# Chunked delta-rule recurrence and indexed sparse latent attention with shared projections

A Trainium2 kernel in Tile, and a series of changes to it. Each change is traced through the code, then its result is given.

phase_as projects the input with split high and low F32R matmuls, stores the pieces to DRAM, and lets the picker score key blocks and write a selection mask per query block, with an exact second pass behind a runtime flag. phase_r walks T in 16 steps of two 64-row chunks: it scales keys by cumulative decays, inverts small triangular blocks on GpSimd, and carries a state that alternates between the two SB tiles. phase_t computes scores against a latent key cache, adds the mask, takes a softmax with its maximum, and multiplies by the latent values. Tagged pools bound the SBUF and PSUM buffers, and data dependences between tile accesses order the engines, with a few manual dependences that fix the place of matmuls sharing a PSUM bank.

## The inputs

The reference program's inputs, by name, type and shape:

~~~text
x: float32 [1, 2048, 1024]
norm_g: float32 [1, 1024]
w_in: float32 [1, 1024, 3076]
mu_shift: float32 [1, 1600]
w0: float32 [1, 512]
w_up: float32 [1, 32, 512]
a0: float32 [1, 512]
a_up: float32 [1, 32, 512]
k_k: float32 [1, 8, 64]
k_a: float32 [1, 8, 64]
r_k: float32 [1, 8, 64]
gn_g: float32 [1, 8, 64]
gn_b: float32 [1, 8, 64]
q_norm_g: float32 [1, 256]
kv_norm_g: float32 [1, 128]
w_uq: float32 [1, 256, 512]
w_uk: float32 [1, 8, 128, 64]
w_uv: float32 [1, 8, 128, 64]
w_qidx: float32 [1, 256, 256]
kidx_g: float32 [1, 64]
kidx_b: float32 [1, 64]
w_out: float32 [1, 1024, 1024]
final_g: float32 [1024]
~~~

## The kernel

This version passes the check below. Parts that the changes do not touch are left out, as marked.

~~~python
from contextlib import ExitStack, contextmanager
import concourse.bass as bass
import concourse.tile as tile
from concourse import mybir
from concourse._compat import with_exitstack
F32 = mybir.dt.float32
F32R = mybir.dt.float32r
BF16 = mybir.dt.bfloat16
I32 = mybir.dt.int32
U16 = mybir.dt.uint16
F16 = mybir.dt.float16
AF = mybir.ActivationFunctionType
OP = mybir.AluOpType
AX = mybir.AxisListType
PSUM = bass.MemoryType.PSUM
T = 2048
D = 1024
NB = 16
NG = 4
KD = 8
HD = 64
NP = 4
TOPK = 256.0
BIG = 2.0 ** 100
STEPS = 12
LOW = -3.0e38
DEC = 0.6065306597126334
C_R, C_K, C_V, C_WD, C_GR, C_QD, C_KV, C_KI, C_WI, C_GA = (
    0, 512, 1024, 1536, 1600, 2112, 2368, 2496, 2560, 2564)
@with_exitstack
def kernel_body(ctx: ExitStack, tc: tile.TileContext, x, norm_g, w_in, mu_shift, w0, w_up, a0, a_up,
# ... lines 32 to 34 left out
    V, S, G, PE = nc.vector, nc.scalar, nc.gpsimd, nc.tensor
    dma = nc.sync.dma_start
    uid = [0]
    def nm(s):
        uid[0] += 1
        return f"{s}_{uid[0]}"
    consts = ctx.enter_context(tc.tile_pool(name="consts", bufs=1))
    def const(shape, dt, name):
        return consts.tile(shape, dt, name=name, tag=name)
    def dram(shape, dt, name):
        return tc.dram_tile(shape, dt, name=name)
# ... lines 46 to 56 left out
    def on_act(b):
        return b % 2 == 0
# ... lines 59 to 72 left out
    def colvec(ap, n, name):
        t = const([128, n], F32, name)
        dma(t, ap.rearrange("(n p) -> p n", p=128))
        return t
# ... lines 77 to 102 left out
    def rpow(out_ap, in_ap):
        G.tensor_tensor(out_ap, in_ap, mhalf[:in_ap.shape[0], :in_ap.shape[-1]], op=OP.pow)
    def f32(ap):
        return ap.bitcast(F32)
    @contextmanager
    def later():
        old = tc.cur_priority
        tc.cur_priority = old + 1000000
        yield
        tc.cur_priority = old
    def pools(stack, name, side):
        return (stack.enter_context(tc.tile_pool(name=name, bufs=1, side=side, reuse_waits="tile")),
                stack.enter_context(tc.tile_pool(name=name + "p", bufs=1, side=side, space=PSUM, reuse_waits="tile")))
# ... lines 116 to 133 left out
    with tc.tile_pool(name="pB", bufs=1) as pb, tc.tile_pool(name="pBp", bufs=1, space=PSUM) as pbp:
        any_bad = pb.tile([128, 1], F32, name="any_bad", tag="any_bad")
        V.tensor_reduce(any_bad, bad, axis=AX.X, op=OP.max)
        rows = pbp.tile([1, 1], F32, name="rows", tag="rows")
        PE.matmul(rows, any_bad, ones1, start=True, stop=True)
        flag = pb.tile([1, 1], I32, name="flag", tag="flag")
        V.tensor_scalar(flag, rows, 0.5, None, op0=OP.is_gt)
        redo = nc.values_load(flag, min_val=0, max_val=1)
        with tc.If(redo > 0):
            again(env)
    if dbg:
        for n in dbg:
            v = locals().get(n)
            for i, t in enumerate(v if isinstance(v, list) else [v]):
                if t is None:
                    continue
                if t.dtype == F32R:
                    t = f32(t)
                o = nc.dram_tensor(f"dbg_{n}_{i}", list(t.shape), t.dtype, kind="ExternalOutput").ap()
                dma(o, t)
class NS:
    def __init__(self, d):
        self.__dict__.update(d)
def picker(e, tls, KI, wi_a, wi_s, fast):
    tc, dma, V, S, G, PE, f32, nm = e.tc, e.dma, e.V, e.S, e.G, e.PE, e.f32, e.nm
    wqh = tls([128, 2, 4, 2, 64], F32R, "wqh")
    wql = tls([128, 2, 4, 2, 64], F32R, "wql")
    cmask = tls([128, 128], F32, "cmask")
    def setup_s():
        wq = tls([128, 512], F32, "rl", 2).rearrange("p (k c) -> p k c", k=2)
        dma(wq, e.w_qidx[0].rearrange("(k p) c -> p k c", p=128))
        for k in range(2):
            src = wq[:, k].rearrange("p (h d) -> p h d", h=4)
            for d in range(2):
                S.activation(wqh[:, k, :, d], src, AF.Copy)
                V.tensor_tensor(wql[:, k, :, d], src, f32(wqh)[:, k, :, d], op=OP.subtract)
        V.memset(cmask, -LOW)
        G.affine_select(cmask, cmask, pattern=[[-1, 128]], base=0, channel_multiplier=1,
                        compare_op=OP.is_ge, fill=LOW)
        for b in range(2):
            mk = tls([128, T], BF16, "mk", 2)
            if b:
                V.memset(mk[:, 0:128], 0.0)
            V.tensor_scalar(mk[:, b * 128:(b + 1) * 128], cmask, 0.0, -BIG, op0=OP.is_lt, op1=OP.mult)
            dma(e.d_mask[b], mk[:, :(b + 1) * 128])
    def queries(j):
        cq = []
        for i in range(2):
            c = tls([128, 2, 256], F32R, f"cq{i}")
            G.dma_start(c, e.d_cq[i][:, :, j * 256:(j + 1) * 256])
            cq.append(c)
        qh = tls([128, 4, 256], F32R, "qh")
        ql = tls([128, 4, 256], F32R, "ql")
        for hp in range(2):
            pq = e.pss.tile([128, 2, 256], F32, name=nm("lg"), tag="lg", bufs=2)
            for h in range(2):
                for k in range(2):
                    wh = wqh[:, k, 2 * hp + h].rearrange("p a b -> p (a b)")
                    wl = wql[:, k, 2 * hp + h].rearrange("p a b -> p (a b)")
                    PE.matmul(pq[:, h], wh, cq[0][:, k], start=k == 0, stop=False)
                    PE.matmul(pq[:, h], wh, cq[1][:, k], start=False, stop=False)
                    PE.matmul(pq[:, h], wl, cq[0][:, k], start=False, stop=k == 1)
            sl = slice(2 * hp, 2 * hp + 2)
            S.activation(qh[:, sl], pq, AF.Copy)
            V.tensor_tensor(ql[:, sl], pq, f32(qh)[:, sl], op=OP.subtract)
        return qh, ql
    def scores(b, qh, ql):
        n = (b + 1) * 128
        xs = tls([128, T], F32, "xs", 2)
        q0 = (b % 2) * 128
        for c0 in range(0, n, 512):
            w = min(512, n - c0)
            wp = max(w, 256)
            for h in range(4):
                lg = e.pss.tile([128, 512], F32, name=nm("lg"), tag="lg", bufs=2)
                PE.matmul(lg[:, :wp], qh[:, h, q0:q0 + 128], KI[:, c0:c0 + wp], start=True, stop=False)
                PE.matmul(lg[:, :wp], ql[:, h, q0:q0 + 128], KI[:, c0:c0 + wp], start=False, stop=True)
                rl = tls([128, 512], F32, "rl", 2)
                S.activation(rl[:, :w], lg[:, :w], AF.Relu, scale=wi_a[:, b, h:h + 1])
                o = xs[:, c0:c0 + w]
                if h == 0:
                    V.tensor_scalar(o, rl[:, :w], wi_s[:, b, 0:1], 0.0, op0=OP.mult, op1=OP.add)
                else:
                    V.scalar_tensor_tensor(o, rl[:, :w], wi_s[:, b, h:h + 1], o, op0=OP.mult, op1=OP.add)
        V.tensor_tensor(xs[:, n - 128:n], xs[:, n - 128:n], cmask, op=OP.min)
        return xs
    if fast:
        halves = tls([128, STEPS + 1], F32, "halves")
        iota8 = tls([128, 8], F32, "iota8")
        powers = tls([128, 3], F32, "powers")
    def setup_fast():
        for i in range(STEPS + 1):
            V.memset(halves[:, i:i + 1], 0.5 ** (i + 1))
        V.memset(powers[:, 0:1], -1.0)
        V.memset(powers[:, 1:3], -2.0 / 3.0)
        for i in range(8):
            V.memset(iota8[:, i:i + 1], i + 1.0)
    def quick(b, xs, on_act):
        n = (b + 1) * 128
        TE = G if on_act else V
        x16 = tls([128, T], F16, "x16", 2)
        mk = tls([128, T], BF16, "mk", 2)
        eq = tls([128, T], BF16, "eq", 1)
        xm = tls([128, T], F32, "xm", 1)
        st = tls([128, 64], F32, "st", 3)
        def col(i, w=1):
            return st[:, i:i + w]
        vm = tls([128, 256], F32, "vm", 1)
        k = n // 256
        V.tensor_reduce(vm, xs[:, :k * 256].rearrange("p (c w) -> p w c", w=256), axis=AX.X, op=OP.max)
        if n % 256:
            V.tensor_tensor(vm[:, :128], vm[:, :128], xs[:, k * 256:n], op=OP.max)
        V.tensor_reduce(col(0), vm, axis=AX.X, op=OP.min)
        V.tensor_reduce(col(1), vm, axis=AX.X, op=OP.max)
        sg = -1.0 if on_act else 1.0
        G.tensor_scalar(col(2, 2), col(0, 2), -1.0, None, op0=OP.mult)
        for i in range(2):
            G.tensor_scalar(col(4 + i), col(i), col(2 + i), None, op0=OP.max)
        G.tensor_scalar(col(8), col(4), col(5), 1e-30, op0=OP.max, op1=OP.max)
        G.tensor_tensor(col(9), col(8), powers[:, 0:1], op=OP.pow)
        S.activation(x16[:, :n - 128], xs[:, :n - 128], AF.Copy, scale=col(9))
        V.tensor_scalar(x16[:, n - 128:n], xs[:, n - 128:n], col(9), -2.0, op0=OP.mult, op1=OP.max)
        G.tensor_scalar(col(4, 2), col(4, 2), col(9), 1e-30, op0=OP.mult, op1=OP.max)
        G.tensor_tensor(col(6, 2), col(4, 2), powers[:, 1:3], op=OP.pow)
        G.tensor_scalar(col(4, 2), col(2, 2) if on_act else col(0, 2), col(9), None, op0=OP.mult)
        G.tensor_tensor(col(4, 2), col(4, 2), col(6, 2), op=OP.mult)
        G.tensor_scalar(col(8), col(5), col(4), sg * 5e-3, op0=OP.subtract, op1=OP.add)
# ... lines 261 to 295 left out
        dma(e.d_mask[b], mk[:, :n])
    def exact(b, xs, on_act):
        n = (b + 1) * 128
        top = tls([128, T], U16, "top", 2)
# ... lines 300 to 311 left out
        def col(i):
            return st[:, i:i + 1]
# ... lines 314 to 330 left out
        def rejected(cnt0, thr, res):
            c = st[:, cnt0:cnt0 + 16]
            if on_act:
                V.tensor_scalar(c, c, float(n), 0.5, op0=OP.add, op1=OP.mult)
            V.scalar_tensor_tensor(c, c, thr, c, op0=OP.is_lt, op1=OP.mult)
            V.tensor_reduce(col(res), c, axis=AX.X, op=OP.max)
# ... lines 337 to 368 left out
        dma(e.d_mask[b], mk[:, :n])
    def choose(js):
        for j in js:
            qh, ql = queries(j)
            for b in (2 * j, 2 * j + 1):
                xs = scores(b, qh, ql)
                with e.later():
                    (quick if fast else exact)(b, xs, e.on_act(b))
                yield
    def setup():
        setup_s()
        if fast:
            setup_fast()
    return setup, choose
def again(env):
    e = NS(env)
    with ExitStack() as st:
        e.ps_, e.pss = e.pools(st, "pS", "left")
        def tls(shape, dt, tag, bufs=1):
            return e.ps_.tile(shape, dt, name=e.nm(tag), tag=tag, bufs=bufs)
        KI = tls([128, T], F32R, "KI")
# ... lines 390 to 402 left out
def phase_as(env):
# ... lines 404 to 407 left out
    def tl(shape, dt, tag, bufs=1):
        return pa.tile(shape, dt, name=nm(tag), tag=tag, bufs=bufs)
    def pst(shape, tag, bufs=1):
        return ps.tile(shape, F32, name=nm(tag), tag=tag, bufs=bufs)
    def t2(dt=F32):
        return tl([128, 512], dt, "t2", 6)
    def tls(shape, dt, tag, bufs=1):
        return e.ps_.tile(shape, dt, name=nm(tag), tag=tag, bufs=bufs)
    gb = tl([128, D], F32, "gb")
    dma(gb, bass.AP(tensor=e.norm_g.tensor, offset=e.norm_g.offset, ap=[[0, 128], [1, D]]))
    KI = tls([128, T], F32R, "KI")
    wi = tls([128, 2, NB, 4], F32, "wi")
    wi_a, wi_s = wi[:, 0], wi[:, 1]
    setup_s, choose = picker(e, tls, KI, wi_a, wi_s, True)
    carry = tl([128, 13], F32, "carry")
    V.memset(carry, 0.0)
    w2s = tl([128, 2, 512], F32R, "w2s")
    def lora_weights():
        raw = tl([128, KD, 128], F32, "wraw", 1).rearrange("p a b -> p (a b)").rearrange("p (a b) -> p a b", a=2)
        V.memset(raw, 0.0)
        for s in (0, 64):
            dma(raw[s:s + 32, 0, :], e.w_up[0])
            dma(raw[s + 32:s + 64, 1, :], e.a_up[0])
        S.activation(w2s, raw, AF.Copy)
        V.tensor_tensor(w2s[64:128], raw[64:128], f32(w2s)[64:128], op=OP.subtract)
    def load_w(cols, pad=False):
        raw = tl([128, KD, 128], F32, "wraw", 1)
        src = e.w_in[0].rearrange("(k p) c -> p k c", p=128)
        if pad:
            G.memset(raw, 0.0)
        for t0, s0, w in cols:
            dma(raw[:, :, t0:t0 + w], src[:, :, s0:s0 + w])
        wh = tl([128, KD, 128], F32R, "wh", 3)
        wl = tl([128, KD, 128], F32R, "wl", 3)
        S.activation(wh, raw, AF.Copy)
        V.tensor_tensor(wl, raw, f32(wh), op=OP.subtract)
        return wh, wl
    XH, XL = {}, {}
# ... lines 446 to 469 left out
    def x_again(g):
        XH[g] = tl([128, KD, 512], F32R, "xh", 2)
        XL[g] = tl([128, KD, 512], F32R, "xl", 2)
        G.dma_start(XH[g], e.d_x[g - 2][0])
        G.dma_start(XL[g], e.d_x[g - 2][1])
    def proj(w, g):
        wh, wl = w
        pm = pst([128, 512], "pm", 3)
        for k in range(KD):
            PE.matmul(pm, wh[:, k], XH[g][:, k], start=k == 0, stop=False)
            PE.matmul(pm, wh[:, k], XL[g][:, k], start=False, stop=False)
            PE.matmul(pm, wl[:, k], XH[g][:, k], start=False, stop=k == KD - 1)
        return pm
    def shift(pm, blk, mu, om):
        m1 = tl([128, 513], F32, "m1", 1)
        G.tensor_copy(m1[:, 0:1], carry[:, blk:blk + 1])
        S.activation(m1[:, 1:513], pm, AF.Copy, scale=mu)
        xs = t2()
        V.scalar_tensor_tensor(xs, pm, om, m1[:, 0:512], op0=OP.mult, op1=OP.add)
        G.tensor_copy(carry[:, blk:blk + 1], m1[:, 512:513])
        return xs
    def row_rsqrt(sqs, ncol, scale, eps, floor=None):
        sm = pst([128, 512], "sm", 1)
        rhs = e.ones1 if ncol == 1 else e.ones2
# ... lines 494 to 506 left out
    def row_spread(rs, ncol):
        pb = pst([128, 512], "tr", 2)
        w = 128 // ncol
        if ncol == 2:
            rx = t2()
            V.tensor_copy(rx.rearrange("p (a b) -> p a b", b=w), rs[:, :8, None].to_broadcast([128, 8, w]))
        for tb in range(4):
            src = rs[:, tb:tb + 1].to_broadcast([128, 128]) if ncol == 1 else rx[:, tb * 128:tb * 128 + 128]
            PE.transpose(pb[:, tb * 128:(tb + 1) * 128], src, ident)
        return pb
    def split_store(t, dst, sl):
        h = t2(F32R)
        l = t2(F32R)
        S.activation(h, t, AF.Copy)
        V.tensor_tensor(l, t, f32(h), op=OP.subtract)
        dma(dst[0][sl], f32(h))
        dma(dst[1][sl], f32(l))
    def index_proj(g, ws):
        t = t2()
        S.activation(t[0:68], proj(ws[0], g)[0:68], AF.Copy)
        qr, sqs = [], []
        for j in range(2):
            pm = proj(ws[1 + j], g)
            qr.append(t2())
            S.activation(qr[j], pm, AF.Copy)
        return t, qr
    def index_group(g, t, qr):
# ... lines 534 to 568 left out
        for j in range(2):
            V.scalar_tensor_tensor(qr[j], qr[j], e.qgc[:, j:j + 1], pb, op0=OP.mult, op1=OP.mult)
            split_store(qr[j], e.d_cq, (slice(None), j, slice(g * 512, g * 512 + 512)))
    def lora(pm, g):
        xs = shift(pm, 12, e.mu_w, e.om_w)
        for r0 in (0, 64):
# ... lines 575 to 579 left out
        def part(p, which, bias, dst):
            def finish():
                pl = pst([128, 512], "tr", 2)
                sl = slice(p * 128, p * 128 + 128)
                PE.matmul(pl, w2s[:, which, sl], wh, start=True, stop=False)
                PE.matmul(pl, w2s[:, which, sl], wl, start=False, stop=True)
                at = t2()
                S.activation(at, pl, AF.Sigmoid, bias=bias[:, p:p + 1])
                dma(dst[p][:, g * 512:g * 512 + 512], at)
            return finish
# ... lines 590 to 619 left out
            def finish():
                pb = row_spread(rs, 2)
                kk = t2()
                V.scalar_tensor_tensor(kk, ks, e.kkc[:, p:p + 1], pb, op0=OP.mult, op1=OP.mult)
                dma(e.d_kk[p][:, gsl], kk)
            return finish
        return job
    def shifted(p, blk, dst):
        def job(pm, g):
            xs = shift(pm, blk + p, e.mu_r[:, blk + p:blk + p + 1], e.om_r[:, blk + p:blk + p + 1])
            dma(dst[p][:, g * 512:g * 512 + 512], xs)
        return job
    def gate(p, dst):
        def job(pm, g):
            sg = t2()
            S.activation(sg, pm, AF.Silu)
            dma(dst[p][:, g * 512:g * 512 + 512], sg)
        return job
    jobs = dict(kv=([(0, C_KV, 128)], latent), lora=([(0, C_WD, 64), (64, C_WD, 64)], lora))
    for p in range(NP):
        c = p * 128
        jobs.update({f"r{p}": ([(0, C_R + c, 128)], shifted(p, 0, e.d_r)), f"gr{p}": ([(0, C_GR + c, 128)], gate(p, e.d_gr)),
                     f"k{p}": ([(0, C_K + c, 128)], keys(p)), f"v{p}": ([(0, C_V + c, 128)], shifted(p, 8, e.d_v)),
                     f"ga{p}": ([(0, C_GA + c, 128)], gate(p, e.d_ga))})
    def visit(gs, rounds, nxt=()):
        late = []
        for i, names in enumerate(rounds):
            some = [(load_w(jobs[n][0]), jobs[n][1]) for n in names.split()]
            for gi, g in enumerate(gs):
                for w, job in some:
                    pm = proj(w, g)
                    for _ in range(2):
                        if late:
                            late.pop(0)()
                    f = job(pm, g)
                    if f:
                        late += f if isinstance(f, list) else [f]
                if i == len(rounds) - 1:
                    while late:
                        late.pop(0)()
                    if nxt:
                        x_again(nxt[gi])
            yield
    def index_weights():
        ws = [load_w([(0, C_KI, 64), (64, C_WI, 4)], pad=True)]
        if not hasattr(e, "kig"):
            e.__dict__.update(e.vectors())
            env.update(e.__dict__)
        return ws + [load_w([(0, C_QD + j * 128, 128)]) for j in range(2)]
    def mix(*gens):
        while next(gens[0], gens) is not gens:
            for x in gens[1:]:
                next(x, None)
    order = (2, 3, 0, 1)
    x_group(2)
# ... lines 675 to 678 left out
            x_group(order[i + 1])
        index_group(g, t, qr)
    lora_weights()
    dma(e.d_ki, f32(KI))
    dma(e.d_wi, wi)
    setup_s()
    shares = choose(range(7, 0, -1))
    for _ in range(2):
        next(shares)
    mix(visit((0, 1), ["r0 gr0 k0", "lora v0 ga0", "kv r1", "gr1 k1", "v1 ga1", "r2 gr2", "k2 v2", "ga2 r3", "gr3 k3",
                       "v3 ga3"], (2, 3)), shares)
    mix(visit((2, 3), ["r0 gr0 k0", "lora v0 ga0", "kv r1", "gr1 k1", "v1 ga1", "r2 gr2", "k2 v2", "ga2 r3", "gr3 k3",
                       "v3 ga3"]), shares)
    for _ in shares:
        pass
def phase_r(env):
    e = NS(env)
    nc, tc, pa, ps, dma, V, S, G, PE, f32, rpow, nm, ident = (
        e.nc, e.tc, e.pr, e.psr, e.dma, e.V, e.S, e.G, e.PE, e.f32, e.rpow, e.nm, e.ident)
    C = 64
    NC = 4
    W = 2 * C
    NU = 2 * NC
    HALF = (slice(0, 64), slice(64, 128))
    ORDER = mybir.DependencyInfo(mybir.DependencyClass.NoSync, mybir.DependencyReason.DATA)
    def tl(shape, dt, tag, bufs=1):
        return pa.tile(shape, dt, name=nm(tag), tag=tag, bufs=bufs)
    def pst(shape, tag, bufs=1):
        return ps.tile(shape, F32, name=nm(tag), tag=tag, bufs=bufs)
    restart = tl([128, NC, C], F32, "restart")
    V.memset(restart, 1.0)
    V.memset(restart[:, :, 0:1], 0.0)
    mask = tl([128, 2, 2, C], F32, "mask")
    V.memset(mask, 1.0)
    for i in range(2):
        V.memset(mask[HALF[i], i, 0], -1.0)
        for hs in HALF:
            for m, op in ((0, OP.is_gt), (1, OP.is_ge)):
                G.affine_select(mask[hs, i, m], mask[hs, i, m], pattern=[[1, C]], base=0, channel_multiplier=-1,
                                compare_op=op, fill=0.0)
    hsum = tl([128, 2, 64], F32, "hsum")
    V.memset(hsum, 0.0)
    for h in range(2):
        V.memset(hsum[HALF[h], h], 1.0)
    SB = []
    for j in range(2):
        SB.append(tl([128, 2, 2, 2, 64], F32, f"S{j}"))
        G.memset(SB[j], 0.0)
    fl = lambda t: t.rearrange("p a b -> p (a b)")
    def prep(tq, i, eC):
        sl = slice(tq * W, tq * W + W)
        u = NS(dict(ps=(i, 2 + i), sl=sl, i=i))
        ld = tl([128, 5, NC, C], F32, "ld", 2)
        u.vt = tl([128, 2, C + W], F32, "vt", 2)
        for g, p in enumerate(u.ps):
            dma(ld[:, :, 2 * g:2 * g + 2].rearrange("p i a b -> p i (a b)"), e.d_rw[p][:, :, sl])
            if tq:
                dma(u.vt[:, g], e.d_v[p][:, tq * W - C:tq * W + W])
            else:
                dma(u.vt[:, g, C:], e.d_v[p][:, sl])
        if not tq:
            G.memset(u.vt[:, :, 0:C], 0.0)
        sw, kk, a, r, k = (ld[:, n] for n in range(5))
        u.r = r
        half = [slice(2 * g, 2 * g + 2) for g in range(2)]
        L = tl([128, NC, C], F32, "L")
        V.tensor_tensor_scan(fl(L), fl(restart), fl(sw), 0.0, OP.mult, OP.add)
        eL = tl([128, NC, C + 1], F32, "eL")
        G.memset(eL[:, :, 0:1], 1.0)
        S.activation(eL[:, :, 1:], L, AF.Exp, scale=-DEC)
        S.activation(L, L, AF.Exp, scale=DEC)
        u.eC = eC[:, i]
        G.tensor_copy(u.eC, eL[:, :, C])
        u.X = tl([128, NC, 2, C], F32, "X", 4)
        u.BK = tl([128, NC, 2, C], F32, "BK", 2)
        bp, kp = u.BK[:, :, i], u.BK[:, :, 1 - i]
        G.tensor_tensor(bp, kk, a, op=OP.mult)
        for p, hf in zip(u.ps, half):
            V.tensor_scalar(a[:, hf], a[:, hf], e.kac[:, p:p + 1], e.oka[:, p:p + 1], op0=OP.mult, op1=OP.add)
        V.tensor_tensor(k, k, a, op=OP.mult)
        V.tensor_tensor(kp, k, L, op=OP.mult)
        G.tensor_tensor(bp, bp, L, op=OP.mult)
        V.tensor_tensor(u.X[:, :, 0], kk, eL[:, :, 0:C], op=OP.mult)
        V.tensor_tensor(u.X[:, :, 1], r, eL[:, :, 1:], op=OP.mult)
        u.E = tl([128, 2, NC, 2 * C], F32, "E", 4)
        mk = mask[:, i].rearrange("p a b -> p (a b)")[:, None, :].to_broadcast([128, NC, 2 * C])
        for h in range(2):
            pe = pst([128, NC, 2 * C], "rp", 1)
            for c in range(NC):
                PE.matmul(pe[:, c], u.BK[HALF[h], c].rearrange("p a b -> p (a b)"),
                          u.X[HALF[h], c].rearrange("p a b -> p (a b)"), start=True, stop=True)
            V.tensor_tensor(u.E[:, h], pe, mk, op=OP.mult)
        for p, hf in zip(u.ps, half):
            V.scalar_tensor_tensor(r[:, hf], r[:, hf], e.rkc[:, p:p + 1], k[:, hf], op0=OP.mult, op1=OP.mult)
        return u
    def prep2(u):
        pb = pst([128, 2, W], "rp", 1)
        PE.matmul(fl(pb), fl(hsum), fl(u.r), start=True, stop=True)
        u.bv = tl([128, 2, W], F32, "bv", 4)
        V.tensor_tensor(u.bv, pb, u.vt[:, :, C:], op=OP.mult)
        u.BT = tl([128, NC, 128], F32, "BT", 4)
        u.SV = tl([128, NC, 128], F32, "SV", 4)
        G.memset(u.SV[HALF[u.i]], 0.0)
        bk = u.BK.rearrange("p c a b -> p c (a b)")
        G.tensor_tensor(bk, bk, u.eC[:, :, None].to_broadcast([128, NC, 2 * C]), op=OP.mult)
        pt = pst([128, NC, 128], "rp", 1)
        for c in range(NC):
            PE.transpose(pt[:, c], u.BK[:, c].rearrange("p a b -> p (a b)"), ident)
        S.activation(u.BT, pt, AF.Copy)
        pt = pst([128, NC, 128], "rp", 1)
        for c in range(NC):
            g, o = divmod(c, 2)
            if u.i:
                PE.transpose(pt[0:64, c], u.vt[:, g, (o + 1) * C:(o + 2) * C], ident)
            else:
                PE.transpose(pt[:, c], u.vt[:, g, o * C:o * C + 128], ident)
        hs = HALF[1 - u.i]
        S.activation(u.SV[hs], pt[hs], AF.Copy)
    def inverse(us):
        du = e.dram([2, 2, NU, 32, 32], F32, nm("du"))
        dx = e.dram([2, 2, NU, 32, 32], F32, nm("dx"))
        A = tl([128, 32, 32], F32, "A")
        for i, u in enumerate(us):
            for k in range(2):
                ps_ = slice(64 * i + k * 32, 64 * i + k * 32 + 32)
                dma(du[k, i].rearrange("u s t -> s u t"),
                    u.E[ps_, :, :, k * 32:k * 32 + 32].rearrange("s h c t -> s (h c) t"))
        for j in range(4):
            dma(A[32 * j:32 * j + 32], du.rearrange("k i u s t -> (k i u) s t"))
        Xr = tl([128, 8, 32], F32, "Xr")
        G.memset(Xr, 0.0)
        for j in range(4):
            G.memset(Xr.rearrange("p i t -> p (i t)")[32 * j:32 * j + 32, j:256:36], 1.0)
        tmp = tl([128, 8, 32], F32, "Xtmp")
        for s in range(31):
            m, w = s // 4 + 1, 31 - s
            G.tensor_tensor(tmp[:, :m, :w], Xr[:, :m, s:s + 1].to_broadcast([128, m, w]),
                            A[:, s:s + 1, s + 1:].to_broadcast([128, m, w]), op=OP.mult)
            G.tensor_tensor(Xr[:, :m, s + 1:], Xr[:, :m, s + 1:], tmp[:, :m, :w], op=OP.add)
        dv = dx.rearrange("k i u (r j) t -> j (k i u) r t", j=4)
        for j in range(4):
            dma(dv[j], Xr[32 * j:32 * j + 32])
        TT = tl([128, NU, 64], F32, "TT", 2)
        for i in range(2):
            G.memset(TT[64 * i + 32:64 * i + 64, :, 0:32], 0.0)
            for k in range(2):
                dma(TT[64 * i + 32 * k:64 * i + 32 * k + 32, :, k * 32:k * 32 + 32],
                    dx[k, i].rearrange("u s t -> s u t"))
        return TT
    def merge(us, TT):
        XT = tl([128, NU, 32], F32, "XT")
        pm = tl([128, NU, 32], F32, "pm")
        pp = pst([128, NU, 32], "ch", 1)
        q = [slice(32 * n, 32 * n + 32) for n in range(4)]
        for i, u in enumerate(us):
            V.transpose(XT[q[2 * i]], TT[q[2 * i], :, 0:32])
            for v in range(NU):
                PE.matmul(pp[q[2 * i + 1], v], u.E[q[2 * i], v // NC, v % NC, 32:64], XT[q[2 * i], v],
                          start=True, stop=True)
            S.activation(pm[q[2 * i + 1]], pp[q[2 * i + 1]], AF.Copy)
        pq = pst([128, NU, 32], "ch", 1)
        for i, u in enumerate(us):
            for v in range(NU):
                PE.matmul(pq[q[2 * i], v], pm[q[2 * i + 1], v], TT[q[2 * i + 1], v, 32:64], start=True, stop=True)
            S.activation(TT[q[2 * i], :, 32:64], pq[q[2 * i]], AF.Copy)
    def chain(us, TT, eC, y, n, o):
        j = (2 * n + o) % 2
        S0, S1 = SB[j], SB[1 - j]
        slots = [(i, g, h) for g in range(2) for h in range(2) for i in range(2)]
        def read(plane, tag):
            pr = pst([128, 2, 128], tag, 1)
            first = {}
            for g, i in ((0, 0), (0, 1), (1, 0), (1, 1)):
                m = PE.matmul(pr[HALF[i], g], us[i].X[:, 2 * g + o, plane], fl(S0[:, i, g]),
                              start=i not in first, stop=False, skip_group_check=True)
                if i in first:
                    tc.add_manual_dep(m.ins, first[i].ins.name, ORDER, reason="first of its half")
                else:
                    first[i] = m
            for i, g, h in slots:
                m = PE.matmul(pr[HALF[i], g, HALF[h]], us[i].E[:, h, 2 * g + o, plane * C:plane * C + C],
                              us[i].SV[:, 2 * g + o, HALF[h]], start=False, stop=True, skip_group_check=True)
                tc.add_manual_dep(m.ins, first[i].ins.name, ORDER, reason="first of its half")
            return pr
        R = tl([128, 2, 128], F32, "R")
        V.tensor_copy(R, read(0, "ch"))
        SP = tl([128, 2, 2, 64], F32, "SP")
        for h in range(2):
            V.tensor_tensor(SP[HALF[h]], S0[HALF[h], :, :, h],
                            eC[HALF[h]].rearrange("p i (g o) -> p i g o", o=2)[:, :, :, o:o + 1].to_broadcast([64, 2, 2, 64]),
                            op=OP.mult)
        pz = pst([128, 2, 128], "ch", 1)
        for i, g, h in slots:
            PE.matmul(pz[HALF[i], g, HALF[h]], TT[HALF[i], h * NC + 2 * g + o], R[HALF[i], g, HALF[h]],
                      start=True, stop=True)
        for i, u in enumerate(us):
            S.activation(u.SV[HALF[i], o::2], pz[HALF[i]], AF.Copy, scale=-1.0)
        pS = pst([128, 2, 2, 64], "ch", 1)
        for i, g, h in slots:
            PE.matmul(pS[HALF[h], i, g], us[i].BT[:, 2 * g + o, HALF[h]], us[i].SV[:, 2 * g + o, HALF[h]],
                      start=True, stop=True)
        for h in range(2):
            V.tensor_tensor(S1[HALF[h], :, :, h], pS[HALF[h]], SP[HALF[h]], op=OP.add)
        S.activation(y[:, o::2], read(1, "py"), AF.Copy)
    def tail(us, y):
        yv = y.rearrange("t c (h i) -> t (c h) i", h=2)
        st = tl([128, 3, NU], F32, "gst", 2)
        V.tensor_reduce(st[:, 0], yv, axis=AX.X, op=OP.add)
        V.tensor_scalar(st[:, 0], st[:, 0], 1.0 / 64, None, op0=OP.mult)
        bc = lambda a: a[:, :, None].to_broadcast([128, NU, 64])
        V.tensor_tensor(yv, yv, bc(st[:, 0]), op=OP.subtract)
        sq = tl([128, NU, 64], F32, "ysq")
        S.activation(sq, yv, AF.Square)
        V.tensor_reduce(st[:, 1], sq, axis=AX.X, op=OP.add)
        V.tensor_scalar(st[:, 1], st[:, 1], 1.0 / 64, 64e-5, op0=OP.mult, op1=OP.add)
        rpow(st[:, 2], st[:, 1])
        V.tensor_tensor(yv, yv, bc(st[:, 2]), op=OP.mult)
        pt = pst([128, NC, 2, C], "py", 1)
        for c in range(NC):
            PE.transpose(pt[:, c].rearrange("p a b -> p (a b)"), y[:, c], ident)
        for i, u in enumerate(us):
            yo = tl([128, 2, W], F32, "yo", 1)
            gr = tl([128, 2, W], F32, "gr")
            for g, p in enumerate(u.ps):
                dma(gr[:, g], e.d_gr[p][:, u.sl])
                S.activation(yo[:, g].rearrange("p (a b) -> p a b", a=2), pt[:, 2 * g:2 * g + 2, i], AF.Identity,
                             scale=e.gng[:, p:p + 1], bias=e.gnb[:, p:p + 1])
            G.tensor_tensor(yo, yo, u.bv, op=OP.add)
            G.tensor_tensor(yo, yo, gr, op=OP.mult)
            for g, p in enumerate(u.ps):
                dma(e.d_y[p][:, u.sl], yo[:, g])
    def prepare(n):
        eC = tl([128, 2, NC], F32, "eC", 2)
        us = [prep(n, i, eC) for i in range(2)]
        TT = inverse(us)
        for u in us:
            prep2(u)
        return us, TT, eC
    N = T // W
    nxt = prepare(0)
    for n in range(N):
        us, TT, eC = nxt
        merge(us, TT)
        if n + 1 < N:
            nxt = prepare(n + 1)
        y = tl([128, NC, 128], F32, "y", 2)
        for o in range(2):
            chain(us, TT, eC, y, n, o)
        with e.later():
            tail(us, y)
def phase_t(env):
    e = NS(env)
    nc, tc, pa, ps, dma, V, S, G, PE, f32, rpow, nm, ident = (
        e.nc, e.tc, e.pa, e.ps, e.dma, e.V, e.S, e.G, e.PE, e.f32, e.rpow, e.nm, e.ident)
    QB = 2
    W = QB * 128
    def tl(shape, dt, tag, bufs=1):
        return pa.tile(shape, dt, name=nm(tag), tag=tag, bufs=bufs)
    def pst(shape, tag, bufs=1):
        return ps.tile(shape, F32, name=nm(tag), tag=tag, bufs=bufs)
    ckT = [tl([128, T], F32R, f"ckT{i}") for i in range(2)]
    ck = [tl([128, NB, 128], F32R, f"ck{i}") for i in range(2)]
    for i in range(2):
        G.dma_start(ckT[i], e.d_ckT[i])
        G.dma_start(ck[i], e.d_ck[i])
    tr = lambda: tl([128, 512], F32, "sc", 10)
    wuk = tr().rearrange("p (h d) -> p h d", h=8)
    dma(wuk, e.w_uk[0].rearrange("h r d -> r h d"))
    wuq = [tr() for k in range(2)]
    for k in range(2):
        dma(wuq[k], e.w_uq[0, k * 128:k * 128 + 128, :])
# ... lines 950 to 964 left out
    for k in range(2):
        for h in range(2):
            hs = slice(h * 64, h * 64 + 64)
            pt = pst([128, 4, 128], "tr", 2)
            for p in range(NP):
                PE.matmul(pt[:, p], uqT[k][hs, p], ukT[hs, p], start=True, stop=True)
            S.activation(wch[:, k, h::2], pt, AF.Copy)
            V.tensor_tensor(wcl[:, k, h::2], pt, f32(wch)[:, k, h::2], op=OP.subtract)
# ... lines 973 to 980 left out
    V.memset(sel0, 1.0)
    G.affine_select(sel0, sel0, pattern=[[2, 2], [1, 2], [0, 64]], base=0, channel_multiplier=-1,
                    compare_op=OP.is_equal, fill=0.0)
    sel = tl([4, 128], F32R, "sel")
    V.tensor_tensor(sel.rearrange("p (a b) -> p a b", a=2), sel0[:, 0], sel0[:, 1], op=OP.add)
    cqs, mks = {}, {}
    def group(g):
        gsl = slice(g * W, g * W + W)
        cqs[g] = []
        for i in range(2):
            c = tl([128, 2, W], F32R, f"cq{i}", 1)
            G.dma_start(c, e.d_cq[i][:, :, gsl])
            cqs[g].append(c)
    def mask_in(g):
        for qb in range(QB * g, QB * g + QB):
            mks[qb] = tl([128, T], BF16, "mk", 3)
            dma(mks[qb][:, :(qb + 1) * 128], e.d_mask[qb])
    def onto(g, p):
        if p == 0:
            group(g)
        cq = cqs[g]
        qh = tl([128, 2, W], F32R, "qh", 2)
        ql = tl([128, 2, W], F32R, "ql", 2)
        pq = pst([128, 2, W], "om", 2)
        for h in range(2):
            for k in range(2):
                PE.matmul(pq[:, h], wch[:, k, 2 * p + h], cq[0][:, k], start=k == 0, stop=False)
                PE.matmul(pq[:, h], wch[:, k, 2 * p + h], cq[1][:, k], start=False, stop=False)
                PE.matmul(pq[:, h], wcl[:, k, 2 * p + h], cq[0][:, k], start=False, stop=k == 1)
        S.activation(qh, pq, AF.Copy)
        V.tensor_tensor(ql, pq, f32(qh), op=OP.subtract)
        return qh, ql
    def attend(g, p, qh, ql):
# ... lines 1014 to 1019 left out
        for q in range(QB):
# ... lines 1021 to 1023 left out
            PR = []
            for h in range(2):
                parts = []
                mx = tl([128, 8], F32, "mx", 4)
                for nt, c0 in enumerate(range(0, n, 512)):
                    w = min(512, n - c0)
                    wp = max(w, 256)
                    pS = pst([128, 512], "s", 1)
                    PE.matmul(pS[:, :wp], qh[:, h, qs], ckT[0][:, c0:c0 + wp], start=True, stop=False)
                    PE.matmul(pS[:, :wp], qh[:, h, qs], ckT[1][:, c0:c0 + wp], start=False, stop=False)
                    PE.matmul(pS[:, :wp], ql[:, h, qs], ckT[0][:, c0:c0 + wp], start=False, stop=True)
                    sc = tl([128, 512], F32, "sc", 10)
                    V.tensor_tensor_reduce(out=sc[:, :w], in0=pS[:, :w], in1=mks[qb][:, c0:c0 + w],
                                           scale=1.0, scalar=LOW, op0=OP.add, op1=OP.max,
                                           accum_out=mx[:, nt:nt + 1])
                    parts.append((sc, w))
                nt = len(parts)
                V.tensor_reduce(mx[:, 4:5], mx[:, :nt], axis=AX.X, op=OP.max, negate=True)
                for i, (sc, w) in enumerate(parts):
                    S.activation(sc[:, :w], sc[:, :w], AF.Exp, bias=mx[:, 4:5], accum_out=sums4[:, q, h, i:i + 1])
                V.tensor_reduce(sums[:, q, h:h + 1], sums4[:, q, h, :nt], axis=AX.X, op=OP.add)
                PR.append(parts)
            po = pst([128, 2, 128], "om", 2)
            for kb in range(0, qb + 1, 2):
                m = min(2, qb + 1 - kb)
                pt = pst([128, 2, 2, 128], "tr", 2)
                for i in range(m):
                    for h in range(2):
                        PE.transpose(pt[:, i, h], PR[h][(kb + i) // 4][0][:, (kb + i) % 4 * 128:(kb + i) % 4 * 128 + 128], ident)
# ... lines 1053 to 1055 left out
                V.tensor_tensor(tw[:, :m], pt[:, :m], f32(th)[:, :m], op=OP.subtract)
                pof = po.rearrange("p a b -> p (a b)")
                for i in range(m):
                    rh = th[:, i].rearrange("p a b -> p (a b)")
                    PE.matmul(pof, ck[0][:, kb + i], rh, start=kb + i == 0, stop=False)
                    PE.matmul(pof, ck[1][:, kb + i], rh, start=False, stop=False)
                for i in range(m):
                    rl = tw[:, i].rearrange("p a b -> p (a b)")
                    PE.matmul(pof, ck[0][:, kb + i], rl, start=False, stop=kb + i == qb)
            S.activation(oh[:, :, qs], po, AF.Copy)
            V.tensor_tensor(ol[:, :, qs], po, f32(oh)[:, :, qs], op=OP.subtract)
        V.reciprocal(sums, sums)
        S.activation(rs[:, :, 0], sums, AF.Copy)
        V.tensor_tensor(rs[:, :, 1], sums, f32(rs)[:, :, 0], op=OP.subtract)
        pf = pst([128, 2, W], "om", 2)
        rsT, pb, pv = pf[0:4, 1], pf[:, 0], pf[:, 1]
        for q in range(QB):
            PE.transpose(rsT[:, q * 128:q * 128 + 128], f32(rs)[:, q].rearrange("p a b -> p (a b)"), ident)
        rh = tl([4, W], F32R, "rh", 1)
        S.activation(rh, rsT, AF.Copy)
        PE.matmul(pb, sel, rh, start=True, stop=True)
        ga = tl([128, W], F32, "ga", 1)
        dma(ga, e.d_ga[p][:, gsl])
# ... lines 1079 to 1081 left out
            ul = uvl[:, p, h:h + 2].rearrange("p a b -> p (a b)")
            PE.matmul(pv, uh, oh[:, h], start=h == 0, stop=False)
            PE.matmul(pv, uh, ol[:, h], start=False, stop=False)
            PE.matmul(pv, ul, oh[:, h], start=False, stop=h == 1)
        V.tensor_tensor(ga, ga, pv, op=OP.mult)
        dma(e.d_y[4 + p][:, gsl], ga)
    items = [(g, p) for g in range(T // W) for p in range(NP)]
    nxt = onto(*items[0])
    for i, (g, p) in enumerate(items):
        if p == 0:
            mask_in(g)
        cur = nxt
        if i + 1 < len(items):
            nxt = onto(*items[i + 1])
        attend(g, p, *cur)
def phase_w(env):
    e = NS(env)
    nc, tc, pa, ps, dma, V, S, G, PE, f32, rpow, nm, ident = (
        e.nc, e.tc, e.pa, e.ps, e.dma, e.V, e.S, e.G, e.PE, e.f32, e.rpow, e.nm, e.ident)
    def tl(shape, dt, tag, bufs=1):
        return pa.tile(shape, dt, name=nm(tag), tag=tag, bufs=bufs)
    def pst(shape, tag, bufs=1):
        return ps.tile(shape, F32, name=nm(tag), tag=tag, bufs=bufs)
# ... lines 1105 to 1140 left out
_INS = ['x', 'norm_g', 'w_in', 'mu_shift', 'w0', 'w_up', 'a0', 'a_up', 'k_k', 'k_a', 'r_k', 'gn_g', 'gn_b',
        'q_norm_g', 'kv_norm_g', 'w_uq', 'w_uk', 'w_uv', 'w_qidx', 'kidx_g', 'kidx_b', 'w_out', 'final_g']
_OUTS = [((1, 2048, 1024), 'float32')]
def kernel(**inputs):
# ... lines 1145 to 1151 left out
    for name in _INS:
        a = _np.ascontiguousarray(inputs[name])
        arrays[f"in_{name}_dram"] = a
        args.append(nc.dram_tensor(f"in_{name}_dram", a.shape, _mybir.dt.from_np(a.dtype), kind="ExternalInput").ap())
    for i, (shape, dtype) in enumerate(_OUTS):
        dt = _mybir.dt.from_np(_np.dtype(dtype))
        args.append(nc.dram_tensor(f"out_{i}_dram", shape, dt, kind="ExternalOutput").ap())
# ... lines 1159 to 1163 left out
~~~

## The check

Each version is built for the chip and then run in the instruction-level simulator with its race detector on. The run must end, and the outputs must be finite and agree with the reference within bounds. A version can fail by a data race (a PSUM bank conflict among them), a semaphore race, a deadlock, NaN or inf, wrong values, a read of memory that it has not written, or a refusal by the build. The simulator fills memory that was never written with NaN and refuses most reads of bytes that still belong to an earlier tile. Tile gives a tile its slot at its first write; tiles of one tag take their slots in the order in which the code first writes them, while other ready work may be reordered; a deadlock over slots is found when the kernel is built.

## Change 1, to the kernel above

~~~diff
--- before.py
+++ after.py
@@ -1001,7 +1001,7 @@
         cq = cqs[g]
         qh = tl([128, 2, W], F32R, "qh", 2)
         ql = tl([128, 2, W], F32R, "ql", 2)
-        pq = pst([128, 2, W], "om", 2)
+        pq = pst([128, 2, W], "om", 1)
         for h in range(2):
             for k in range(2):
                 PE.matmul(pq[:, h], wch[:, k, 2 * p + h], cq[0][:, k], start=k == 0, stop=False)
@@ -1043,7 +1043,7 @@
                     S.activation(sc[:, :w], sc[:, :w], AF.Exp, bias=mx[:, 4:5], accum_out=sums4[:, q, h, i:i + 1])
                 V.tensor_reduce(sums[:, q, h:h + 1], sums4[:, q, h, :nt], axis=AX.X, op=OP.add)
                 PR.append(parts)
-            po = pst([128, 2, 128], "om", 2)
+            po = pst([128, 2, 128], "om", 1)
             for kb in range(0, qb + 1, 2):
                 m = min(2, qb + 1 - kb)
                 pt = pst([128, 2, 2, 128], "tr", 2)
@@ -1067,7 +1067,7 @@
         V.reciprocal(sums, sums)
         S.activation(rs[:, :, 0], sums, AF.Copy)
         V.tensor_tensor(rs[:, :, 1], sums, f32(rs)[:, :, 0], op=OP.subtract)
-        pf = pst([128, 2, W], "om", 2)
+        pf = pst([128, 2, W], "om", 1)
         rsT, pb, pv = pf[0:4, 1], pf[:, 0], pf[:, 1]
         for q in range(QB):
             PE.transpose(rsT[:, q * 128:q * 128 + 128], f32(rs)[:, q].rearrange("p a b -> p (a b)"), ident)
~~~

The change cuts the PSUM tag "om", shared by pq in onto and by po and pf in attend, from two slots to one. Two things are to be checked: whether every pq, po and pf can have its last access without waiting on a later "om" tile, and whether pq of the next item can be drained into qh and ql while the current item still holds its own.

pq is [128, 2, W] with W = 256, so 512 fp32 or one 2 KiB bank, and all three requests now name "om" with 1. First writes of the tag come in the order pq of item 0, pq of item 1, then po, po and pf of item 0, then pq of item 2. pq ends at `V.tensor_tensor(ql, pq, f32(qh), op=OP.subtract)`. While po accumulates, the printed PSUM request is pt, of tag "tr"; po ends at the subtraction into ol. pf ends at `V.tensor_tensor(ga, ga, pv, op=OP.mult)`. None of these last accesses takes a later "om" tile as input, so the slot passes down the row.

qh and ql have two slots each, so pq of item 1 drains into the second pair while attend reads the first. pq of item 2 gets the bank after pf of item 0, hence after both its po tiles. Each po is built from the PR pieces of its own q, and the two together need every pS matmul on item 0's qh and ql. That pair is free for item 2, and every wait points backwards in code order.

Verdict: it passes the check.

Result: the version passed the check.

## Change 2, to the kernel above

~~~diff
--- before.py
+++ after.py
@@ -722,7 +722,7 @@
         V.memset(hsum[HALF[h], h], 1.0)
     SB = []
     for j in range(2):
-        SB.append(tl([128, 2, 2, 2, 64], F32, f"S{j}"))
+        SB.append(tl([128, 2, 2, 64], F32, f"S{j}"))
         G.memset(SB[j], 0.0)
     fl = lambda t: t.rearrange("p a b -> p (a b)")
     def prep(tq, i, eC):
@@ -848,8 +848,8 @@
         def read(plane, tag):
             pr = pst([128, 2, 128], tag, 1)
             first = {}
-            for g, i in ((0, 0), (0, 1), (1, 0), (1, 1)):
-                m = PE.matmul(pr[HALF[i], g], us[i].X[:, 2 * g + o, plane], fl(S0[:, i, g]),
+            for i, g, h in slots:
+                m = PE.matmul(pr[HALF[i], g, HALF[h]], us[i].X[HALF[h], 2 * g + o, plane], S0[HALF[h], i, g],
                               start=i not in first, stop=False, skip_group_check=True)
                 if i in first:
                     tc.add_manual_dep(m.ins, first[i].ins.name, ORDER, reason="first of its half")
@@ -860,13 +860,11 @@
                               us[i].SV[:, 2 * g + o, HALF[h]], start=False, stop=True, skip_group_check=True)
                 tc.add_manual_dep(m.ins, first[i].ins.name, ORDER, reason="first of its half")
             return pr
-        R = tl([128, 2, 128], F32, "R")
+        R = tl([128, 2, 128], F32, "R", 2)
         V.tensor_copy(R, read(0, "ch"))
-        SP = tl([128, 2, 2, 64], F32, "SP")
-        for h in range(2):
-            V.tensor_tensor(SP[HALF[h]], S0[HALF[h], :, :, h],
-                            eC[HALF[h]].rearrange("p i (g o) -> p i g o", o=2)[:, :, :, o:o + 1].to_broadcast([64, 2, 2, 64]),
-                            op=OP.mult)
+        SP = tl([128, 2, 2, 64], F32, "SP", 2)
+        V.tensor_tensor(SP, S0, eC.rearrange("p i (g o) -> p i g o", o=2)[:, :, :, o:o + 1].to_broadcast([128, 2, 2, 64]),
+                        op=OP.mult)
         pz = pst([128, 2, 128], "ch", 1)
         for i, g, h in slots:
             PE.matmul(pz[HALF[i], g, HALF[h]], TT[HALF[i], h * NC + 2 * g + o], R[HALF[i], g, HALF[h]],
@@ -877,8 +875,7 @@
         for i, g, h in slots:
             PE.matmul(pS[HALF[h], i, g], us[i].BT[:, 2 * g + o, HALF[h]], us[i].SV[:, 2 * g + o, HALF[h]],
                       start=True, stop=True)
-        for h in range(2):
-            V.tensor_tensor(S1[HALF[h], :, :, h], pS[HALF[h]], SP[HALF[h]], op=OP.add)
+        V.tensor_tensor(S1, pS, SP, op=OP.add)
         S.activation(y[:, o::2], read(1, "py"), AF.Copy)
     def tail(us, y):
         yv = y.rearrange("t c (h i) -> t (c h) i", h=2)
~~~

The change stores the state SB without its off-diagonal blocks, splits the state matmuls of read by head, merges the SP and S1 updates, and double-buffers R and SP. Two things are to be checked: whether each start matmul in pr clears its half before any other product lands there, and whether S0, eC, pS and SP agree in layout and the half-partition contraction gives the block-diagonal product.

For each i, the product (g, h) = (0, 0) is first[i]: its start flag clears HALF[i] of the bank once, and the manual dependence places the other state products and the E products of that half behind it. The clearing order stands. ORDER is of class NoSync, however: it fixes a place in the PE stream and adds no wait.

The stationary operand `us[i].X[HALF[h], 2 * g + o, plane]` now has 64 rows, starting at partition 0 or 64. In read(1, "py") take i = 1, g = 0. The h = 0 product runs in row tile 0 and the h = 1 product in row tile 64; both write 64 columns on partitions 64-127 of one bank. One instruction wrote this plane of X and one wrote S0, so the second product has nothing to wait for. The Trainium skill, page "PSUM — Partial Sum Buffer", says that writes from different row tiles of one tiling mode to one bank and quadrant collide, an error from four columns up.

The second place agrees: S0, SP, pS and S1 are all [128, 2, 2, 64], eC widens to that shape, and half h contracts into block (h, h). The two writes still race.

Verdict: it fails with a data race.

Result: the version failed with a data race.

~~~text
PsumBankConflict: PSUM bank conflict (core 0): PE WRITE(py_1318_7861) and the earlier PE WRITE(py_1318_7861) both use PSUM bank 7, partitions 64-95, and nothing orders them: the earlier instruction is PE instruction #3352 and engine PE is only synchronized with PE instructions through #3341. PSUM collision: two Tensor Engine matmuls from different row tiles (stationary operands at SBUF partitions 0 and 64, tiling mode 64x64) write the same PSUM bank quadrant (partitions 64-127 and 64-127) without ordering. The PE array runs different row tiles of one tiling mode concurrently; on trn2 this is NRT error 1004 (PSUM_COLLISION) at 4 or more fp32 columns per matmul and silently wrong sums at 1-2 columns. Order the two with a semaphore wait, or put them on different banks. (neuron-cc's scheduler fences such pairs, in a pass concourse does not run; Tile serializes the accesses to each PSUM bank.)
[cut]
~~~

## Change 3, to the kernel above

~~~diff
--- before.py
+++ after.py
@@ -154,7 +154,7 @@
 class NS:
     def __init__(self, d):
         self.__dict__.update(d)
-def picker(e, tls, KI, wi_a, wi_s, fast):
+def picker(e, tls, KI, wi_a, wi_s, fast, spare=None):
     tc, dma, V, S, G, PE, f32, nm = e.tc, e.dma, e.V, e.S, e.G, e.PE, e.f32, e.nm
     wqh = tls([128, 2, 4, 2, 64], F32R, "wqh")
     wql = tls([128, 2, 4, 2, 64], F32R, "wql")
@@ -199,7 +199,7 @@
         return qh, ql
     def scores(b, qh, ql):
         n = (b + 1) * 128
-        xs = tls([128, T], F32, "xs", 2)
+        xs = spare(b)[:, 0:512] if spare and n <= 512 else tls([128, T], F32, "xs", 2)
         q0 = (b % 2) * 128
         for c0 in range(0, n, 512):
             w = min(512, n - c0)
@@ -231,8 +231,12 @@
     def quick(b, xs, on_act):
         n = (b + 1) * 128
         TE = G if on_act else V
-        x16 = tls([128, T], F16, "x16", 2)
-        mk = tls([128, T], BF16, "mk", 2)
+        if n <= 512:
+            x16 = spare(b)[:, 512:768].bitcast(F16)
+            mk = spare(b)[:, 768:1024].bitcast(BF16)
+        else:
+            x16 = tls([128, T], F16, "x16", 2)
+            mk = tls([128, T], BF16, "mk", 2)
         eq = tls([128, T], BF16, "eq", 1)
         xm = tls([128, T], F32, "xm", 1)
         st = tls([128, 64], F32, "st", 3)
@@ -418,7 +422,12 @@
     KI = tls([128, T], F32R, "KI")
     wi = tls([128, 2, NB, 4], F32, "wi")
     wi_a, wi_s = wi[:, 0], wi[:, 1]
-    setup_s, choose = picker(e, tls, KI, wi_a, wi_s, True)
+    spares = {}
+    def spare(b):
+        if b not in spares:
+            spares[b] = tl([128, D], F32, "xt", 2)
+        return spares[b]
+    setup_s, choose = picker(e, tls, KI, wi_a, wi_s, True, spare)
     carry = tl([128, 13], F32, "carry")
     V.memset(carry, 0.0)
     w2s = tl([128, 2, 512], F32R, "w2s")
@@ -682,13 +691,13 @@
     dma(e.d_ki, f32(KI))
     dma(e.d_wi, wi)
     setup_s()
-    shares = choose(range(7, 0, -1))
+    shares = choose((7, 6, 5, 4, 3, 1, 2))
     for _ in range(2):
         next(shares)
     mix(visit((0, 1), ["r0 gr0 k0", "lora v0 ga0", "kv r1", "gr1 k1", "v1 ga1", "r2 gr2", "k2 v2", "ga2 r3", "gr3 k3",
                        "v3 ga3"], (2, 3)), shares)
-    mix(visit((2, 3), ["r0 gr0 k0", "lora v0 ga0", "kv r1", "gr1 k1", "v1 ga1", "r2 gr2", "k2 v2", "ga2 r3", "gr3 k3",
-                       "v3 ga3"]), shares)
+    mix(visit((2, 3), ["r0 gr0 k0", "lora v0 ga0", "kv r1", "gr1 k1", "v1 ga1", "r2 gr2", "k2 v2", "ga2 r3 gr3",
+                       "k3 v3 ga3"]), shares)
     for _ in shares:
         pass
 def phase_r(env):
@@ -779,8 +788,6 @@
         u.BT = tl([128, NC, 128], F32, "BT", 4)
         u.SV = tl([128, NC, 128], F32, "SV", 4)
         G.memset(u.SV[HALF[u.i]], 0.0)
-        bk = u.BK.rearrange("p c a b -> p c (a b)")
-        G.tensor_tensor(bk, bk, u.eC[:, :, None].to_broadcast([128, NC, 2 * C]), op=OP.mult)
         pt = pst([128, NC, 128], "rp", 1)
         for c in range(NC):
             PE.transpose(pt[:, c], u.BK[:, c].rearrange("p a b -> p (a b)"), ident)
@@ -861,7 +868,7 @@
                 tc.add_manual_dep(m.ins, first[i].ins.name, ORDER, reason="first of its half")
             return pr
         R = tl([128, 2, 128], F32, "R")
-        V.tensor_copy(R, read(0, "ch"))
+        S.activation(R, read(0, "ch"), AF.Copy)
         SP = tl([128, 2, 2, 64], F32, "SP")
         for h in range(2):
             V.tensor_tensor(SP[HALF[h]], S0[HALF[h], :, :, h],
@@ -938,9 +945,6 @@
         return ps.tile(shape, F32, name=nm(tag), tag=tag, bufs=bufs)
     ckT = [tl([128, T], F32R, f"ckT{i}") for i in range(2)]
     ck = [tl([128, NB, 128], F32R, f"ck{i}") for i in range(2)]
-    for i in range(2):
-        G.dma_start(ckT[i], e.d_ckT[i])
-        G.dma_start(ck[i], e.d_ck[i])
     tr = lambda: tl([128, 512], F32, "sc", 10)
     wuk = tr().rearrange("p (h d) -> p h d", h=8)
     dma(wuk, e.w_uk[0].rearrange("h r d -> r h d"))
@@ -984,6 +988,11 @@
     sel = tl([4, 128], F32R, "sel")
     V.tensor_tensor(sel.rearrange("p (a b) -> p a b", a=2), sel0[:, 0], sel0[:, 1], op=OP.add)
     cqs, mks = {}, {}
+    def latents(c):
+        for i in range(2):
+            G.dma_start(ckT[i][:, c * 512:c * 512 + 512], e.d_ckT[i][:, c * 512:c * 512 + 512])
+        for i in range(2):
+            G.dma_start(ck[i][:, 4 * c:4 * c + 4], e.d_ck[i][:, 4 * c:4 * c + 4])
     def group(g):
         gsl = slice(g * W, g * W + W)
         cqs[g] = []
@@ -996,7 +1005,7 @@
             mks[qb] = tl([128, T], BF16, "mk", 3)
             dma(mks[qb][:, :(qb + 1) * 128], e.d_mask[qb])
     def onto(g, p):
-        if p == 0:
+        if p == 0 and g:
             group(g)
         cq = cqs[g]
         qh = tl([128, 2, W], F32R, "qh", 2)
@@ -1085,11 +1094,16 @@
             PE.matmul(pv, ul, oh[:, h], start=False, stop=h == 1)
         V.tensor_tensor(ga, ga, pv, op=OP.mult)
         dma(e.d_y[4 + p][:, gsl], ga)
+    group(0)
+    mask_in(0)
+    latents(0)
     items = [(g, p) for g in range(T // W) for p in range(NP)]
     nxt = onto(*items[0])
     for i, (g, p) in enumerate(items):
-        if p == 0:
+        if p == 0 and g:
             mask_in(g)
+        if p == 1 and g % 2 == 0 and g < 6:
+            latents(g // 2 + 1)
         cur = nxt
         if i + 1 < len(items):
             nxt = onto(*items[i + 1])
~~~

The change places small blocks' picker buffers in "xt" tiles, reorders shares and rounds, drops the multiplication of BK by eC, copies R on the scalar engine, and loads ckT and ck in chunks. Two things are to be checked: whether u.BT carries the decay that the S1 update needs, and whether each spare(b) tile gets an "xt" slot and holds xs, x16 and mk without overlap.

`S.activation(L, L, AF.Exp, scale=DEC)` turns L into a growing exponential, and bp and kp are multiplied by it. The update into S1 needs that factor times u.eC, the opposite exponential at the chunk's last step. The two removed lines of prep2 were where u.BK met u.eC. `S.activation(u.BT, pt, AF.Copy)` now stores the bare transposes, while SP is still S0 times eC.

In chain, R takes X times S0, pz turns R into u.SV, and pS multiplies u.SV by u.BT. The missing decay therefore enters the state anew in each of 32 chunks. The negative exponent in X does not undo it across channels: L differs by channel, so a late row can carry a slowly decaying channel of S0 into a fast one, scaled up by the difference. sw is a Sigmoid output, so a channel's exponent over a chunk lies between 0 and 64 · 0.6065 ≈ 39, and the differences compound over the chunks until they pass 88.7, where fp32 ends. pS, of tag "ch", becomes nonfinite and is read by the add into S1.

The second place holds. The list given to choose has n <= 512 only for b = 2 and 3, which makes two tiles for two "xt" slots. Columns 0:512 hold xs, 512:768 hold 512 F16 values and 768:1024 hold 512 BF16 values, without overlap.

Verdict: it produces NaN or inf.

Result: the version produced NaN or inf.

~~~text
NonfiniteError: ch_1380_8286 has 183 nonfinite elements, 1.116943359375%
~~~

## Change 4, to the kernel above

~~~diff
--- before.py
+++ after.py
@@ -154,7 +154,7 @@
 class NS:
     def __init__(self, d):
         self.__dict__.update(d)
-def picker(e, tls, KI, wi_a, wi_s, fast):
+def picker(e, tls, KI, wi_a, wi_s, fast, spare=None):
     tc, dma, V, S, G, PE, f32, nm = e.tc, e.dma, e.V, e.S, e.G, e.PE, e.f32, e.nm
     wqh = tls([128, 2, 4, 2, 64], F32R, "wqh")
     wql = tls([128, 2, 4, 2, 64], F32R, "wql")
@@ -199,7 +199,7 @@
         return qh, ql
     def scores(b, qh, ql):
         n = (b + 1) * 128
-        xs = tls([128, T], F32, "xs", 2)
+        xs = spare(b)[:, 0:512] if spare and n <= 512 else tls([128, T], F32, "xs", 2)
         q0 = (b % 2) * 128
         for c0 in range(0, n, 512):
             w = min(512, n - c0)
@@ -231,8 +231,12 @@
     def quick(b, xs, on_act):
         n = (b + 1) * 128
         TE = G if on_act else V
-        x16 = tls([128, T], F16, "x16", 2)
-        mk = tls([128, T], BF16, "mk", 2)
+        if n <= 512:
+            x16 = spare(b)[:, 512:768].bitcast(F16)
+            mk = spare(b)[:, 768:1024].bitcast(BF16)
+        else:
+            x16 = tls([128, T], F16, "x16", 2)
+            mk = tls([128, T], BF16, "mk", 2)
         eq = tls([128, T], BF16, "eq", 1)
         xm = tls([128, T], F32, "xm", 1)
         st = tls([128, 64], F32, "st", 3)
@@ -418,7 +422,12 @@
     KI = tls([128, T], F32R, "KI")
     wi = tls([128, 2, NB, 4], F32, "wi")
     wi_a, wi_s = wi[:, 0], wi[:, 1]
-    setup_s, choose = picker(e, tls, KI, wi_a, wi_s, True)
+    spares = {}
+    def spare(b):
+        if b not in spares:
+            spares[b] = tl([128, D], F32, "xt", 2)
+        return spares[b]
+    setup_s, choose = picker(e, tls, KI, wi_a, wi_s, True, spare)
     carry = tl([128, 13], F32, "carry")
     V.memset(carry, 0.0)
     w2s = tl([128, 2, 512], F32R, "w2s")
@@ -682,13 +691,13 @@
     dma(e.d_ki, f32(KI))
     dma(e.d_wi, wi)
     setup_s()
-    shares = choose(range(7, 0, -1))
+    shares = choose((7, 6, 5, 4, 3, 1, 2))
     for _ in range(2):
         next(shares)
     mix(visit((0, 1), ["r0 gr0 k0", "lora v0 ga0", "kv r1", "gr1 k1", "v1 ga1", "r2 gr2", "k2 v2", "ga2 r3", "gr3 k3",
                        "v3 ga3"], (2, 3)), shares)
-    mix(visit((2, 3), ["r0 gr0 k0", "lora v0 ga0", "kv r1", "gr1 k1", "v1 ga1", "r2 gr2", "k2 v2", "ga2 r3", "gr3 k3",
-                       "v3 ga3"]), shares)
+    mix(visit((2, 3), ["r0 gr0 k0", "lora v0 ga0", "kv r1", "gr1 k1", "v1 ga1", "r2 gr2", "k2 v2", "ga2 r3 gr3",
+                       "k3 v3 ga3"]), shares)
     for _ in shares:
         pass
 def phase_r(env):
@@ -803,8 +812,8 @@
                 ps_ = slice(64 * i + k * 32, 64 * i + k * 32 + 32)
                 dma(du[k, i].rearrange("u s t -> s u t"),
                     u.E[ps_, :, :, k * 32:k * 32 + 32].rearrange("s h c t -> s (h c) t"))
-        for j in range(4):
-            dma(A[32 * j:32 * j + 32], du.rearrange("k i u s t -> (k i u) s t"))
+        dma(A.rearrange("l s t -> l (s t)"),
+            du.rearrange("k i u s t -> (k i u) (s t)")[None].to_broadcast([4, 32, 1024]))
         Xr = tl([128, 8, 32], F32, "Xr")
         G.memset(Xr, 0.0)
         for j in range(4):
@@ -815,9 +824,7 @@
             G.tensor_tensor(tmp[:, :m, :w], Xr[:, :m, s:s + 1].to_broadcast([128, m, w]),
                             A[:, s:s + 1, s + 1:].to_broadcast([128, m, w]), op=OP.mult)
             G.tensor_tensor(Xr[:, :m, s + 1:], Xr[:, :m, s + 1:], tmp[:, :m, :w], op=OP.add)
-        dv = dx.rearrange("k i u (r j) t -> j (k i u) r t", j=4)
-        for j in range(4):
-            dma(dv[j], Xr[32 * j:32 * j + 32])
+        dma(dx.rearrange("k i u (r j) t -> j (k i u) r t", j=4), Xr)
         TT = tl([128, NU, 64], F32, "TT", 2)
         for i in range(2):
             G.memset(TT[64 * i + 32:64 * i + 64, :, 0:32], 0.0)
@@ -861,7 +868,7 @@
                 tc.add_manual_dep(m.ins, first[i].ins.name, ORDER, reason="first of its half")
             return pr
         R = tl([128, 2, 128], F32, "R")
-        V.tensor_copy(R, read(0, "ch"))
+        S.activation(R, read(0, "ch"), AF.Copy)
         SP = tl([128, 2, 2, 64], F32, "SP")
         for h in range(2):
             V.tensor_tensor(SP[HALF[h]], S0[HALF[h], :, :, h],
@@ -938,9 +945,6 @@
         return ps.tile(shape, F32, name=nm(tag), tag=tag, bufs=bufs)
     ckT = [tl([128, T], F32R, f"ckT{i}") for i in range(2)]
     ck = [tl([128, NB, 128], F32R, f"ck{i}") for i in range(2)]
-    for i in range(2):
-        G.dma_start(ckT[i], e.d_ckT[i])
-        G.dma_start(ck[i], e.d_ck[i])
     tr = lambda: tl([128, 512], F32, "sc", 10)
     wuk = tr().rearrange("p (h d) -> p h d", h=8)
     dma(wuk, e.w_uk[0].rearrange("h r d -> r h d"))
@@ -984,6 +988,11 @@
     sel = tl([4, 128], F32R, "sel")
     V.tensor_tensor(sel.rearrange("p (a b) -> p a b", a=2), sel0[:, 0], sel0[:, 1], op=OP.add)
     cqs, mks = {}, {}
+    def latents(c):
+        for i in range(2):
+            G.dma_start(ckT[i][:, c * 512:c * 512 + 512], e.d_ckT[i][:, c * 512:c * 512 + 512])
+        for i in range(2):
+            G.dma_start(ck[i][:, 4 * c:4 * c + 4], e.d_ck[i][:, 4 * c:4 * c + 4])
     def group(g):
         gsl = slice(g * W, g * W + W)
         cqs[g] = []
@@ -996,7 +1005,7 @@
             mks[qb] = tl([128, T], BF16, "mk", 3)
             dma(mks[qb][:, :(qb + 1) * 128], e.d_mask[qb])
     def onto(g, p):
-        if p == 0:
+        if p == 0 and g:
             group(g)
         cq = cqs[g]
         qh = tl([128, 2, W], F32R, "qh", 2)
@@ -1085,11 +1094,16 @@
             PE.matmul(pv, ul, oh[:, h], start=False, stop=h == 1)
         V.tensor_tensor(ga, ga, pv, op=OP.mult)
         dma(e.d_y[4 + p][:, gsl], ga)
+    group(0)
+    mask_in(0)
+    latents(0)
     items = [(g, p) for g in range(T // W) for p in range(NP)]
     nxt = onto(*items[0])
     for i, (g, p) in enumerate(items):
-        if p == 0:
+        if p == 0 and g:
             mask_in(g)
+        if p == 1 and g % 2 == 0 and g < 6:
+            latents(g // 2 + 1)
         cur = nxt
         if i + 1 < len(items):
             nxt = onto(*items[i + 1])
~~~

The change places small blocks' picker buffers in "xt" tiles, reorders shares and rounds, merges the A loads and dx stores of inverse, copies R on the scalar engine, and chunks the ckT and ck loads. Two things are to be checked: whether each spare(b) tile gets an "xt" slot and holds xs, x16 and mk without overlap, and whether the merged DMAs keep every element's place.

choose((7, 6, 5, 4, 3, 1, 2)) visits b = 2 to 15, and n <= 512 holds only for b = 2 and 3. spares therefore adds two "xt" tiles against bufs 2, and no printed line after setup_s() asks for a third. A tile has 1024 words per partition: xs takes 0:512, x16 takes 512:768 as 512 F16 values, mk takes 768:1024 as 512 BF16 values. With n at most 512 the three stay apart, and x16 and mk lie in a tile whose slot scores already obtained.

du flattens to 32 rows of 1024. Four broadcast copies make 128 rows, so row 32j + q of A receives row q, the mapping of the four separate loads. Only the source repeats, which the Trainium skill, page "DMA: Bandwidth & Descriptors", allows. In the store, partition 32j + q and slot r go to row 4r + j of unit q; eight r by four j name each of 32 rows once.

The latent chunks also arrive in time: group g reads ck blocks up to 2g + 1, hence chunks up to g // 2; chunk 0 is requested before the first item, and chunks c = 1 to 3 at g = 2c - 2. The longest rounds still name three jobs, which fit the three "wh" and "wl" slots.

Verdict: it passes the check.

Result: the version passed the check.
